# A change to a kernel

A Trainium2 kernel in Tile. Each change is traced through the code before it is run; then its result is given, and at the end why.

## The inputs

From the reference program:

~~~python
D_MODEL = 1024
BATCH = 1
SEQ = 1024
DEPTH = 1
N_HEADS = 8
HEAD_DIM = 64
ATTN_WIDTH = N_HEADS * HEAD_DIM
IDX_HEADS = 8
IDX_DIM = 64
TOPK_MAX = 256
Q_BLOCK = 128
CONV_CH = 512
CONV_WIDTH = 31
D_FF = -(-8 * D_MODEL // (3 * 256)) * 256
N_MOD = 6
EPS = 1e-6
kernel_name = "hybrid_dsa_conformer_gated_block"
_drawn_inputs = setup_inputs
def setup_inputs(seed: int = 0) -> dict:
    key = jax.random.key(seed)
    ks = jax.random.split(key, 20)
    n_in = sum(_in_split_sizes())
    def nrm(k, shape, fan_in, gain=1.0):
        return jax.random.normal(k, shape, jnp.float32) * (gain * fan_in ** -0.5)
    def gain_vec(k, shape):
        return 1.0 + 0.02 * jax.random.normal(k, shape, jnp.float32)
    def small(k, shape):
        return 0.02 * jax.random.normal(k, shape, jnp.float32)
    return {
        "x": jax.random.normal(ks[0], (BATCH, SEQ, D_MODEL), jnp.float32),
        "c": jax.random.normal(ks[1], (BATCH, D_MODEL), jnp.float32),
        "norm_mix_g": gain_vec(ks[2], (DEPTH, D_MODEL)),
        "w_in": nrm(ks[3], (DEPTH, D_MODEL, n_in), D_MODEL),
        "w_dw": nrm(ks[4], (DEPTH, CONV_WIDTH, 1, CONV_CH), CONV_WIDTH),
        "b_dw": small(ks[5], (DEPTH, CONV_CH)),
        "conv_ln_g": gain_vec(ks[6], (DEPTH, CONV_CH)),
        "conv_ln_b": small(ks[7], (DEPTH, CONV_CH)),
        "w_attn_proj": nrm(ks[8], (DEPTH, ATTN_WIDTH, D_MODEL), ATTN_WIDTH),
        "w_conv_proj": nrm(ks[9], (DEPTH, CONV_CH, D_MODEL), CONV_CH),
        "w_out": nrm(ks[10], (DEPTH, D_MODEL, D_MODEL), D_MODEL),
        "norm_ffn_g": gain_vec(ks[11], (DEPTH, D_MODEL)),
        "w_ffn_in": nrm(ks[12], (DEPTH, D_MODEL, 2 * D_FF), D_MODEL),
        "w_ffn_out": nrm(ks[13], (DEPTH, D_FF, D_MODEL), D_FF),
        "w_ada": nrm(ks[14], (DEPTH, D_MODEL, N_MOD * D_MODEL), D_MODEL, 0.5),
        "b_ada": small(ks[15], (DEPTH, N_MOD * D_MODEL)),
        "norm_final_g": gain_vec(ks[16], (D_MODEL,)),
    }
def setup_inputs(seed=0):
    import zlib
    import numpy as np
    out = dict(_drawn_inputs(seed))
    spreads = {}
    factors = {'norm_mix_g': 5.052,
     'b_dw': 8.0,
     'conv_ln_g': 24.801,
     'conv_ln_b': 25.67,
     'norm_ffn_g': 8.0,
     'norm_final_g': 8.029}
    for name, (base, spread) in spreads.items():
        noise = np.random.default_rng([zlib.crc32(name.encode()), seed]).standard_normal(out[name].shape)
        drawn = base * np.exp(spread * noise) if base else spread * noise
        out[name] = __import__('jax').numpy.asarray(drawn.astype(out[name].dtype))
    for name, factor in factors.items():
        out[name] = (out[name] * factor).astype(out[name].dtype)
    return out
~~~

## The kernel

This version passes the check below. Parts that the changes do not touch are left out, as marked.

~~~python
import numpy as np
from collections import deque
from contextlib import ExitStack
import concourse.bass as bass
import concourse.tile as tile
from concourse import mybir
from concourse.masks import make_identity
from concourse._compat import with_exitstack
F32 = mybir.dt.float32
F32R = mybir.dt.float32r
I32 = mybir.dt.int32
AF = mybir.ActivationFunctionType
# ... lines 13 to 15 left out
P = 128
S = 1024
D = 1024
KC = 8
# ... lines 20 to 23 left out
CW = 31
# ... lines 25 to 29 left out
C_UA, C_UG, C_GA, C_GB = 2120, 2632, 3144, 4168
@with_exitstack
def block_kernel(ctx, tc, x, c, norm_mix_g, w_in, w_dw, b_dw, conv_ln_g, conv_ln_b, w_attn_proj,
                 w_conv_proj, w_out, norm_ffn_g, w_ffn_in, w_ffn_out, w_ada, b_ada, norm_final_g, out):
    nc = tc.nc
    v_ = nc.vector
    s_ = nc.scalar
    g_ = nc.gpsimd
    x = x[0]
    out = out[0]
    w_in = w_in[0]
    w_ffn_in = w_ffn_in[0]
    w_ffn_out = w_ffn_out[0]
    w_ada = w_ada[0]
# ... lines 44 to 47 left out
    def nm(base):
        uid[0] += 1
        return f"{base}_{uid[0]}"
    cpool = ctx.enter_context(tc.tile_pool(name="cpool", bufs=1))
    wpool = ctx.enter_context(tc.tile_pool(name="wpool", bufs=2))
    hpool = ctx.enter_context(tc.tile_pool(name="hpool", bufs=2))
    ps1 = ctx.enter_context(tc.tile_pool(name="ps1", bufs=2, space=PSUM))
# ... lines 55 to 58 left out
        return cpool.tile(shape, dt, name=name, tag=name)
    def H(name):
        return hpool.tile([P, KC, 2, 512], F32R, name=nm(name), tag="H")
    def pj():
        return ps1.tile([P, 512], F32, name=nm("pj"), tag="pj", bufs=2)
    def pt():
        return ps1.tile([P, 512], F32, name=nm("pt"), tag="pt", bufs=2)
    def pv():
        return ps1.tile([P, 512], F32, name=nm("pv"), tag="pv", bufs=1)
    def qk():
        return ps1.tile([P, 512], F32, name=nm("qk"), tag="qk", bufs=3)
    def dram(name, shape):
        return dpool.tile(list(shape), F32, name=name, tag=name)
    ident = cst([P, P], "ident")
    make_identity(nc, ident)
    ones = cst([P, 1], "ones")
    g_.memset(ones, 1.0)
    def rsqrt(dst, src, n, scale):
        v = cpool.tile([P, n], F32, name=nm("rv"), tag=f"rv{n}", bufs=2)
        hv = cpool.tile([P, n], F32, name=nm("rh"), tag=f"rh{n}", bufs=2)
        tmp = cpool.tile([P, n], F32, name=nm("rs"), tag=f"rs{n}", bufs=2)
        v_.tensor_scalar(v, src, scale, EPS, op0=ALU.mult, op1=ALU.add)
        v_.tensor_scalar(dst.bitcast(I32), v.bitcast(I32), 1, None, op0=ALU.logical_shift_right)
        v_.tensor_scalar(hv, src, -0.5 * scale, -0.5 * EPS, op0=ALU.mult, op1=ALU.add)
        v_.tensor_scalar(dst.bitcast(I32), dst.bitcast(I32), -1.0, RSQRT_MAGIC, op0=ALU.mult, op1=ALU.add)
        for _ in range(3):
            if n == 1:
                v_.scalar_tensor_tensor(tmp, dst, hv, dst, op0=ALU.mult, op1=ALU.mult)
            else:
                v_.tensor_tensor(tmp, hv, dst, op=ALU.mult)
                v_.tensor_tensor(tmp, tmp, dst, op=ALU.mult)
            v_.scalar_tensor_tensor(dst, tmp, 1.5, dst, op0=ALU.add, op1=ALU.mult)
    def after(ins, prev):
# ... lines 92 to 109 stand in the diff
    off = {}
    FIRST = ("c", "b_ada", "g_mix", "g_ffn", "b_dw")
    pos = 0
    for name, ap, n in (
        ("g_mix", norm_mix_g[0], 8), ("g_ffn", norm_ffn_g[0], 8), ("c", c[0], 8),
        ("b_dw", b_dw[0], 4), ("ln_g", conv_ln_g[0], 4), ("ln_b", conv_ln_b[0], 4), ("b_ada", b_ada[0], 48),
    ):
        eng = nc.scalar if name in FIRST else nc.sync
        eng.dma_start(rows[pos : pos + n, :], ap.rearrange("(r q) -> r q", q=P))
        off[name] = pos
        pos += n
    nrow = pos
    dwrows = rpool.tile([CW * 4, P], F32, name="dwrows", tag="dwrows")
    nc.scalar.dma_start(dwrows, w_dw[0].rearrange("j o (r q) -> (j o r) q", q=P))
    cols = cst([P, nrow], "cols")
    dwc = cst([P, CW * 4], "dwc")
    p_ = pj()
    nc.tensor.transpose(p_[:, :nrow], rows[:nrow, :], ident[:nrow, :nrow])
    v_.tensor_copy(cols, p_[:, :nrow])
    p_ = pj()
    nc.tensor.transpose(p_[:, : CW * 4], dwrows, ident[: CW * 4, : CW * 4])
    v_.tensor_scalar(dwc, p_[:, : CW * 4], 0.5, None, op0=ALU.mult)
    ln_half = cols[:, off["ln_g"] : off["ln_g"] + 8]
    v_.tensor_scalar(ln_half, ln_half, 0.5, None, op0=ALU.mult)
    rstack.close()
    def col(name, i):
        return cols[:, off[name] + i : off[name] + i + 1]
    cact = cst([P, KC], "cact")
    c_col = cols[:, off["c"] : off["c"] + KC]
    s_.activation(cact, c_col, AF.Tanh, scale=0.5)
    v_.scalar_tensor_tensor(cact, cact, 1.0, c_col, op0=ALU.add, op1=ALU.mult)
    v_.tensor_scalar(cact, cact, 0.5, None, op0=ALU.mult)
    mods = cst([P, 48], "mods")
    def norm_tiles(xt, junk):
        n = len(xt)
        ss = cpool.tile([P, n], F32, name=nm("ss"), tag=f"ss{n}", bufs=2)
        rst = cpool.tile([P, n], F32, name=nm("rst"), tag=f"rst{n}", bufs=2)
        for i, t in enumerate(xt):
# ... lines 148 to 158 stand in the diff
            return st_pool.tile(list(shape), F32, name=nm(name), tag=tag, bufs=bufs)
        def load_x(half):
            for t in range(half * 4, half * 4 + 4):
                xt = T("x", "x", 8)
                nc.sync.dma_start(xt, x[t * P : (t + 1) * P, :])
# ... lines 164 to 242 stand in the diff
                for half in range(2):
                    d, p_ = h0[half][:, k], pp[half]
                    nc.tensor.matmul(p_, wh[:, k, :], d[:, 0, :], start=(k == 0), stop=False)
                    nc.tensor.matmul(p_, wh[:, k, :], d[:, 1, :], start=False, stop=False)
# ... lines 247 to 275 stand in the diff
        d = tiles[half][:, k] if not isinstance(tiles[half], list) else tiles[half][k]
        if isinstance(d, tuple):
            return d
        return d[:, 0, :], d[:, 1, :]
    def mm_block(w, rhs, evac, m=P, nk=KC, halves=(0, 1), bank=pj):
        wh, wl = w
        for half in halves:
            p_ = bank()
            for k in range(nk):
                hh, hl = hview(rhs, half, k)
                nc.tensor.matmul(p_[:m], wh[:, k, :], hh, start=(k == 0), stop=False)
                nc.tensor.matmul(p_[:m], wh[:, k, :], hl, start=False, stop=False)
                nc.tensor.matmul(p_[:m], wl[:, k, :], hh, start=False, stop=(k == nk - 1))
            evac(half, p_)
    def mm_steps(load, rhs, evac, m=P, nk=KC, side=0):
        wh, wl = load()
        for half in range(2):
            p_ = pj()
            for k in range(nk):
# ... lines 295 to 297 left out
                nc.tensor.matmul(p_[:m], wl[:, k, :], hh, start=False, stop=(k == nk - 1))
                if k == nk - 1:
                    evac(half, p_)
                yield
        run_side(side)
    def proj(n0, evac, m=P, side=0, places=None):
        return mm_steps(lambda: load_wcols(w_in, n0, m, places=places), h0, evac, m, side=side)
# ... lines 305 to 324 left out
    def drain(gen=None):
        while fillq and (gen is None or gen in fillq):
            step()
        while soon:
            soon.pop(0)[1]()
    def cyc(fs):
        i = 0
        while True:
            yield fs[i % len(fs)]()
            i += 1
    def hs(half):
# ... lines 336 to 341 stand in the diff
    def HT(name, tag, bufs):
        return tpool.tile([P, 512], F32, name=nm(name), tag=tag, bufs=bufs)
    PCOLS = {2: 768, 3: 512, 4: 640, 5: 768, 6: 896, 7: 1024}
    def PB(name, tb):
        return apool.tile([P, PCOLS[tb]], F32, name=nm(name), tag=f"P{tb}", bufs=1)
    def AT(name, tag, shape, dt=F32, bufs=1):
        return apool.tile(list(shape), dt, name=nm(name), tag=tag, bufs=bufs)
    M = [apool.tile([P, (tb + 1) * P], F32, name=f"M{tb}", tag=f"M{tb}") for tb in range(TB)]
    NEARLY, NPOOL, SU, SI, SB, RI = 2, 1, 2, 1, 3, 1.4
    RA, S3, SP = 42.0, 58, 2
    def tap(cc, j):
# ... lines 353 to 388 stand in the diff
            nc.tensor.transpose(pm[:KC, :P], mods[:, seg * 8 : seg * 8 + 8], ident)
# ... lines 390 to 396 stand in the diff
        yield
# ... lines 398 to 405 stand in the diff
        yield
    def side_work():
        yield from rest_mod()
        z, y = (AT(t, "PT", (P, 1024), bufs=2) for t in ("gz", "gy"))
        nc.sync.dma_start(z, z_d[2])
        yield from conv_pool(2, z, y, 512, S, lambda i: AT("pr", ("osh", "yl")[i % 2], (P, 512)))
    sides = [side_work()]
    def run_side(n):
        for _ in range(n):
            next(sides[0], None)
    y_d = [dram(f"y{i}", (P, S)) for i in range(4)]
    z_d = [dram(f"z{i}", (P, S)) for i in range(4)]
    zs = []
    for cc in range(4):
        sg = [HT("usig", "sg", 3) for _ in range(2)]
        z = QT("z", dt=F32)
        def evac_g(half, p_):
            s_.activation(sg[half], p_, AF.Tanh, scale=0.5)
        def evac_a(half, p_):
            v_.scalar_tensor_tensor(z[:, hs(half)], sg[half], 1.0, p_, op0=ALU.add, op1=ALU.mult)
        if cc == 0:
            w_next = load_wcols(w_in, C_UG + P, places=[QT("wq") for _ in range(2)])
# ... lines 428 to 430 left out
        else:
            for n0, ev in ((C_UG, evac_g), (C_UA, evac_a)):
                if cc == 1 and n0 == C_UG:
                    fillq.append(mm_steps(lambda: w_next, h0, ev, side=SU))
                else:
                    places = [QT("wq") for _ in range(2)] if cc == 1 else None
                    fillq.append(proj(n0 + cc * P, ev, side=SU, places=places))
                drain()
        zs.append(z)
        if cc >= NEARLY:
            nc.scalar.dma_start(z_d[cc], z)
    def conv_tiles(cc):
        z, y = AT("cz", "cz", (P, 1024)), AT("cy", "cy", (P, 1024))
        nc.sync.dma_start(z, z_d[cc])
        return z, y
    def dconv(cc, z, y, end=S, prev=None):
        first = v_.tensor_scalar(y[:, :end], z[:, :end], tap(cc, CW - 1), col("b_dw", cc), op0=ALU.mult, op1=ALU.add)
        if prev is not None:
            after(first, prev)
        for lo in range(0, end, 512):
            hi = lo + 512
            for sft in range(1, CW):
                a = max(lo, sft)
                v_.scalar_tensor_tensor(y[:, a:hi], z[:, a - sft : hi - sft], tap(cc, CW - 1 - sft), y[:, a:hi],
                                        op0=ALU.mult, op1=ALU.add)
        nc.scalar.dma_start(y_d[cc][:, :end], y[:, :end])
# ... lines 457 to 459 left out
    def stack_k(half, src, hh, ll):
        sl = hs(half)
        s_.activation(hh[0:64, sl], src, AF.Copy)
        s_.activation(hh[64:128, sl], src, AF.Copy)
        v_.tensor_tensor(ll[0:64, sl], src, hh[0:64, sl].bitcast(F32), op=ALU.subtract)
        v_.tensor_tensor(ll[64:128, sl], src, hh[0:64, sl].bitcast(F32), op=ALU.subtract)
    def evac_ki(half, p_):
        stack_k(half, p_[0:64, :], KHH, KLL)
        v_.tensor_copy(wiT[0:8, hs(half)], p_[64:72, :])
    wi = cst([P, TB, 8], "wi")
    fillq.append(proj(C_KI, evac_ki, m=72, side=1))
    drain()
    def stack_q(half, p_, r, q, scale):
        sl = hs(half)
        o = 64 - r
        s_.activation(q[r : r + 64, sl], p_[r : r + 64, :], AF.Copy, scale=scale)
        v_.scalar_tensor_tensor(q[o : o + 64, sl], p_[r : r + 64, :], scale, q[r : r + 64, sl].bitcast(F32),
                                op0=ALU.mult, op1=ALU.subtract)
    def parts(L):
        return [(0, L)] if L <= 512 else [(0, L // 2), (L // 2, L)]
    def qk_mm(q, hh, ll, tb):
        res = [(qk(), a, b) for a, b in parts((tb + 1) * P)]
        for kt, st in ((hh, True), (ll, False)):
# ... lines 483 to 486 left out
    def proj_qi(jb):
        QSI[jb] = qs = [QT("QSI") for _ in range(2)]
# ... lines 489 to 491 left out
        yield from proj(C_QI + jb * P, evac_qi, side=1)
    sga_d = [dram(f"sga{i}", (P, S)) for i in range(KC)]
    sgb_d = [dram(f"sgb{i}", (P, S)) for i in range(KC)]
    o_d = [dram(f"o{i}", (P, S)) for i in range(4)]
    q_d = [dram(f"q{i}", (P, S)) for i in range(KC)]
    def gate(n0, dst, side=0):
        def evac(half, p_):
            sg = HT("gsig", "sg", 3)
            s_.activation(sg, p_, AF.Tanh, scale=0.5)
            nc.scalar.dma_start(dst[:, hs(half)], sg)
        return proj(n0, evac, side=side)
    QS, KH, KL, VT = {}, {}, {}, {}
    def proj_q(p):
        QS[p] = qs = [QT("QS") for _ in range(2)]
# ... lines 506 to 508 left out
        yield from proj(C_Q + p * P, evac_q)
    def proj_k(p):
        KH[p], KL[p] = kh, kl = [[QT(n) for _ in range(2)] for n in ("KH", "KL")]
        def evac_k(half, p_):
            sl = hs(half)
            for a in range(2):
                r = a * 64
                hh, ll = kh[a], kl[a]
                s_.activation(hh[r : r + 64, sl], p_[r : r + 64, :], AF.Copy)
                v_.tensor_tensor(ll[r : r + 64, sl], p_[r : r + 64, :], hh[r : r + 64, sl].bitcast(F32),
                                 op=ALU.subtract)
                for t_ in (hh, ll):
                    nc.sync.dma_start(t_[64 - r : 128 - r, sl].bitcast(F32), t_[r : r + 64, sl].bitcast(F32))
        yield from proj(C_K + p * P, evac_k)
    def proj_v(p):
        VT[p] = vt = [QT("V", (P, 4, 2, 2, 64)) for _ in range(2)]
        v32s = []
        def evac_v(half, p_):
            v32 = HT("v32", "sg", 3)
            s_.activation(v32, p_, AF.Copy)
            v32s.append(v32)
        def turn(half):
            v32 = v32s[half]
            t_ = pt()
            for i in range(4):
                nc.tensor.transpose(t_[:, i * P : (i + 1) * P], v32[:, i * P : (i + 1) * P], ident)
            tv = t_.rearrange("p (c h d) -> p c h d", c=4, h=2)
            s_.activation(vt[half][:, :, :, 0, :], tv, AF.Copy)
            v_.tensor_tensor(vt[half][:, :, :, 1, :], tv, vt[half][:, :, :, 0, :].bitcast(F32), op=ALU.subtract)
        for i, _ in enumerate(proj(C_V + p * P, evac_v)):
            yield
            if i == KC + 3:
                turn(0)
        soon.append([6, lambda: turn(1)])
    def gb(n, side=0):
        return gate(C_GB + n * P, sgb_d[n], side)
    qis = [proj_qi(jb) for jb in range(4)]
    fillq += qis + [proj_q(0), proj_k(0), proj_v(0)]
    fillq += [gate(C_GA + n * P, sga_d[n], SB) for n in range(KC)] + [gb(n, SB) for n in range(4)]
    fill(8)
    p_ = pt()
# ... lines 550 to 556 stand in the diff
            L = (tb + 1) * P
            if tb % 2:
                run_side(SI)
            for a in range(2):
                j = jb * 2 + a
                r = PB("relu", tb)
                for t_, c0, c1 in qk_mm(QSI[jb][a], KHH, KLL, tb):
                    s_.activation(r[:, c0:c1], t_[:, : c1 - c0], AF.Relu, scale=64.0 ** -0.5)
                if j == 0:
                    v_.tensor_scalar(M[tb], r[:, :L], wi[:, tb, 0:1], None, op0=ALU.mult)
                else:
                    v_.scalar_tensor_tensor(M[tb], r[:, :L], wi[:, tb, j : j + 1], M[tb], op0=ALU.mult, op1=ALU.add)
                fill(RI)
    for tb in range(2, TB):
        dsl = M[tb][:, tb * P : (tb + 1) * P]
        g_.affine_select(dsl, dsl, pattern=[[-1, P]], compare_op=ALU.is_ge, fill=-BIG, base=0, channel_multiplier=1)
    DD = apool.tile([P, 1024], F32, name="DD", tag="cz", bufs=1)
    g_.iota(DD, pattern=[[1, 1024]], base=-896, channel_multiplier=-1, allow_small_or_imprecise_dtypes=True)
    for tb in range(2):
        L = (tb + 1) * P
        v_.tensor_copy(M[tb], DD[:, (7 - tb) * P : 1024])
        dsl = M[tb][:, tb * P : L]
        g_.affine_select(dsl, dsl, pattern=[[-1, P]], compare_op=ALU.is_ge, fill=-BIG, base=0, channel_multiplier=1)
    for cc in range(NEARLY):
        dconv(cc, zs[cc], AT("cy", "cy", (P, 1024)))
    drain()
    for _ in sides[0]:
        pass
    mod_rows()
    blks = [2, 3, 4, 5, 6, 7]
# ... lines 587 to 598 left out
    for it in range(32):
        bit = 31 - it
        mult = -1.0 if bit == 31 else float(2 ** bit)
        for i in range(nd, nb):
            L = (blks[i] + 1) * P
            jk = PB("jka", blks[i])
            s_.activation(jk[:, :L], M[blks[i]], AF.Sign, scale=-1.0, bias=F[cur][:, i : i + 1],
# ... lines 606 to 622 left out
    for i in range(nd, nb):
# ... lines 624 to 627 left out
        up2 = AT("up2", "o", (P, 1024))
# ... lines 629 to 631 left out
    tl = slice(nd, nb)
# ... lines 633 to 641 left out
    for i, tb in enumerate(blks):
# ... lines 643 to 645 left out
        cum = AT("cum", "o", (P, 1024))
# ... lines 647 to 654 left out
    def ln_load(half, i):
        yls[half, i] = yl = AT("yl", "yl", (P, 4, P)) if i % 2 else HT("yl", "sg", 3).rearrange("p (a b) -> p a b", a=4)
        tb = half * 4 + i
        for cc in range(4):
            nc.sync.dma_start(yl[:, cc, :], y_d[cc][:, tb * P : (tb + 1) * P])
    def ln_stats(half, i):
        if i == 0:
            zn[half] = [AT("zn", t, (P, 1024)) for t in ("cy", "cz")]
        yl = yls[half, i]
        t_ = pt()
        for cc in range(4):
            nc.tensor.transpose(t_[:, cc * P : (cc + 1) * P], yl[:, cc, :], ident)
        zv = zn[half][i // 2][:, (i % 2) * 512 : (i % 2) * 512 + 512]
        s_.activation(zv, t_, AF.Copy)
        st6 = cpool.tile([P, 6], F32, name=nm("st6"), tag="st6", bufs=2)
        mv = cpool.tile([P, 2], F32, name=nm("mv"), tag="mv", bufs=2)
        rs = cpool.tile([P, 1], F32, name=nm("rsd"), tag="rsd", bufs=2)
# ... lines 672 to 674 left out
        v_.tensor_scalar(zv, zv, mv[:, 0:1], rs, op0=ALU.subtract, op1=ALU.mult)
    def ln_back(half, cc):
        t_ = pt()
        for i in range(4):
            o0 = (i % 2) * 512 + cc * P
            nc.tensor.transpose(t_[:, i * P : (i + 1) * P], zn[half][i // 2][:, o0 : o0 + P], ident)
        c32, th = HT("c32", "sg", 3), AT("th", "yl", (P, 512))
        s_.activation(c32, t_, AF.Identity, scale=col("ln_g", cc), bias=col("ln_b", cc))
        s_.activation(th, t_, AF.Tanh, scale=col("ln_g", cc), bias=col("ln_b", cc))
        v_.scalar_tensor_tensor(c32, th, 1.0, c32, op0=ALU.add, op1=ALU.mult)
        nc.scalar.dma_start(c_d[cc][:, hs(half)], c32)
    packs = ([[0], [1, 3], [2]], [[0], [1], [2], [3], [4], [5, 7], [6]])
    pairs = [{} for _ in range(4)]
    groups = [dict(p=p, a=a, half=half) for p in range(4) for a in range(2) for half in range(2)]
    first_ttr = []
    def unit(g, tb):
        p, a, pair = g["p"], g["a"], pairs[g["p"]]
        if not pair:
            for n in ("sums", "mins"):
                pair[n] = cpool.tile([P, TB, 2, 2], F32, name=nm(n), tag=n, bufs=2)
            g_.memset(pair["sums"], 0.0)
        if "pr" not in g:
            if g["half"] == 0:
                t0, t1 = PB("P", 2), PB("P", 3)
                g["pr"] = {0: t0[:, 0:128], 1: t0[:, 128:384], 2: t0[:, 384:768], 3: t1}
            else:
                g["pr"] = {t: PB("P", t) for t in range(4, 8)}
        init = 3.0e38
        res = qk_mm(QS[p][a], KH[p][a], KL[p][a], tb)
        for i, (t_, c0, c1) in enumerate(res):
# ... lines 705 to 707 left out
            first_ttr.append(ttr)
            init = m
        for i, (t_, c0, c1) in enumerate(res):
            s_.activation(g["pr"][tb][:, c0:c1], t_[:, : c1 - c0], AF.Exp, scale=-1.0, bias=m,
                          accum_out=pair["sums"][:, tb, a, i : i + 1])
    def turn_pack(g, pk):
        t_ = pt()
        q0 = 0
        where = {}
        for cch in pk:
            where[cch] = q0
            for tb in range(g["half"] * 4, g["half"] * 4 + 4):
                if tb >= cch:
                    nc.tensor.transpose(t_[:, q0 : q0 + P], g["pr"][tb][:, cch * P : (cch + 1) * P], ident)
                    q0 += P
        PT = AT("PT", "PT", (P, 2, 512), F32R, 2)
        s_.activation(PT[:, 0, :q0], t_[:, :q0], AF.Copy)
        v_.tensor_tensor(PT[:, 1, :q0], t_[:, :q0], PT[:, 0, :q0].bitcast(F32), op=ALU.subtract)
        return PT, where
    def pv_pack(g, pk, PT, where):
        p, a, half, pair = g["p"], g["a"], g["half"], pairs[g["p"]]
        last = pk is packs[half][-1]
        if pk is packs[half][0]:
            g["acc"] = pv()
        acc = g["acc"]
        for cch in pk:
            n = min(4, half * 4 + 4 - cch) * P
            lhs = VT[p][cch // 4][:, cch % 4, a, :, :]
            for e in range(2):
                nc.tensor.matmul(acc[:, 512 - n :], lhs, PT[:, e, where[cch] : where[cch] + n],
                                 start=(cch == 0 and e == 0), stop=(last and cch == pk[-1] and e == 1))
        if last:
            r = a * 64
            if "o" not in pair:
                pair["o"] = AT("o", "o", (P, 1024))
            o = pair["o"]
            t2 = AT("osh", "osh", (P, 512))
            os = o[r : r + 64, hs(half)]
            s_.activation(t2[r : r + 64, :], acc[64 - r : 128 - r, :], AF.Copy)
            s_.activation(os, acc[r : r + 64, :], AF.Copy)
            v_.tensor_tensor(os, os, t2[r : r + 64, :], op=ALU.add)
    def pair_sums(p):
        inv = cpool.tile([P, TB, 2], F32, name=nm("inv"), tag="inv", bufs=2)
        sums = pairs[p]["sums"]
        v_.tensor_tensor(inv, sums[:, :, :, 0], sums[:, :, :, 1], op=ALU.add)
        v_.reciprocal(inv, inv)
        pairs[p]["invr"] = []
        for half in range(2):
            invr = HT("invr", "sg", 3) if half else AT("invr", "osh", (P, 512))
            v_.tensor_copy(invr.rearrange("p (t h d) -> p t h d", t=4, h=2),
                           inv[:, half * 4 : half * 4 + 4, :].unsqueeze(3).to_broadcast([P, 4, 2, 64]))
            pairs[p]["invr"].append(invr)
    def pair_end(p, half):
        o, invr = pairs[p]["o"], pairs[p]["invr"][half]
        t_ = pt()
        for i in range(4):
            nc.tensor.transpose(t_[:, i * P : (i + 1) * P], invr[:, i * P : (i + 1) * P], ident)
        v_.tensor_tensor(o[:, hs(half)], o[:, hs(half)], t_, op=ALU.mult)
# ... lines 766 to 769 left out
    def split_c(half, cc):
        if half and mT[1] is None:
            mT[1] = H("mT")
        cl = AT("cl", ("cy", "cz")[cc % 2], (P, 512))
        nc.sync.dma_start(cl, c_d[cc][:, hs(half)])
        if half:
            hi, lo = (mT[1][:, 2 * cc + e, 0, :] for e in range(2))
        else:
            d = QT("cT", (P, 2, 512))
            hi, lo = d[:, 0, :], d[:, 1, :]
        s_.activation(hi, cl, AF.Copy)
        v_.tensor_tensor(lo, cl, hi.bitcast(F32), op=ALU.subtract)
        cT[half].append((hi, lo))
    def split_2(_, i):
        for e in range(2):
            split_c(i // 2, i % 2 * 2 + e)
    def conv_steps(n):
        if n == 0:
            mT[0] = H("mT")
        sgb = AT("sgb", ("cy", "cz")[n % 2], (P, 1024))
        nc.sync.dma_start(sgb, sgb_d[n])
        def evac_c(half, p_):
            sb = sgb[:, hs(half)]
            v_.scalar_tensor_tensor(sb, sb, 1.0, p_, op0=ALU.add, op1=ALU.mult)
            nc.scalar.dma_start(q_d[n][:, hs(half)], sb)
        yield from mm_steps(lambda: load_wcols(w_cp, n * P, P, 4), cT, evac_c, nk=4)
    beside = [
# ... lines 797 to 799 left out
        [gb(7)] + [conv_steps(n) for n in range(KC)],
# ... lines 801 to 805 left out
    for i in range(4):
        for at, f, half, gap in LN_AT:
            ln_at.setdefault((2, at + gap * i), []).append((f, half, i))
        ln_at[3, 1 + i] = [(split_2, 0, i)]
    def split_o(p, half, place):
        if p < 3:
            ol = HT("ol", "sg", 3)
            nc.sync.dma_start(ol, o_d[p][:, hs(half)])
        else:
            ol = pairs[3]["o"][:, hs(half)]
        if isinstance(place, str):
            d = AT("oT", place, (P, 2, 512), F32R, bufs=2 if place == "PT" else 1)
            hi, lo = d[:, 0, :], d[:, 1, :]
        else:
            hi, lo = (AT("oT", t, (P, 512), F32R) for t in place)
        s_.activation(hi, ol, AF.Copy)
        last_o[0] = v_.tensor_tensor(lo, ol, hi.bitcast(F32), op=ALU.subtract)
        oT[half].append((hi, lo))
    oT, last_o = [[], []], [None]
    o_places = ["M7", ("M3", "M4"), ("M5", "M6"), ("P3", "P4"), "P7", ("P5", "P6"), "PT", "PT"]
    unit_at = ([2, 3, 4], [1, 2, 3, 4])
    held = deque()
# ... lines 828 to 840 left out
    for gi, g in enumerate(groups):
        p, half = g["p"], g["half"]
        if g["a"] == 0 and half == 0:
# ... lines 844 to 847 left out
            if p == 0:
                z3, y3 = conv_tiles(3)
                sides[0] = conv_pool(3, z3, y3, 512, S, lambda i: AT("pr", "yl", (P, 512)))
            if p == 1:
                dconv(3, z3, y3, 512, first_ttr[3])
            if p == 2:
                for _ in sides[0]:
                    pass
# ... lines 856 to 863 left out
        for i, pk in enumerate(packs[half]):
# ... lines 865 to 871 left out
            held.append((g, pk, *turned))
# ... lines 873 to 890 left out
    sF = cst([P, KC], "sF")
    v_.scalar_tensor_tensor(sF, mods[:, 32:40], 1.0, cols[:, off["g_ffn"] : off["g_ffn"] + KC],
# ... lines 893 to 895 left out
    def load_wrows(w, k, hi, lo, grow):
        st = wpool.tile([P, 1024], F32, name=nm("ws"), tag="ws", bufs=2)
        nc.sync.dma_start(st, w[k * P : (k + 1) * P, :])
        after(v_.tensor_tensor(st, st, grow, op=ALU.mult), last_o[0])
        s_.activation(hi, st, AF.Copy)
        g_.tensor_tensor(lo, st, hi.bitcast(F32), op=ALU.subtract)
    def load_row(dst, seg):
        nc.sync.dma_start(dst, rows_d[seg].rearrange("a b -> (a b)").unsqueeze(0).to_broadcast([P, D]))
    def quarter(name):
        return gpool.tile([P, 4, 2, 512], F32R, name=nm(name), tag="qr", bufs=3)
    def E8(name, dt=F32R):
        return gpool.tile([P, 2, 1024], dt, name=nm(name), tag="e8", bufs=1)
    grow_m = AT("gm", "o", (P, 1024))
    load_row(grow_m, 2)
    wo = {}
    d_ap = cyc([pj, pj, qk, qk, qk])
    def load_ap(n):
        return load_wcols(w_ap, n * P, P, 4, st=None if n % 2 else AT("wsp", "P2", (P, 512)))
    w_next = load_ap(0)
    for n in range(KC):
        t_ = AT("sga", ("cy", "cz")[n % 2], (P, 1024))
        nc.sync.dma_start(t_, sga_d[n])
        sga = [t_[:, hs(half)] for half in range(2)]
        q = [AT("q", t, (P, 512)) for t in ("osh", "yl")]
        for half in range(2):
# ... lines 921 to 930 left out
        mm_block(w, oT, evac_m, nk=4, bank=lambda: next(d_ap))
        if n == 7:
            wo[n] = [wpool.tile([P, 1024], F32R, name=nm(t), tag=t, bufs=2) for t in ("wh", "wl")]
# ... lines 934 to 946 left out
    def mm_rows(dst, stat, w, first, last):
        sh, sl = stat
# ... lines 949 to 956 left out
    def wo_norm(tb, xl, d):
# ... lines 958 to 961 left out
        rst = norm_tiles([xl], lambda _: xn)
# ... lines 963 to 965 left out
        half, i = tb // 4, tb % 4
# ... lines 967 to 1011 left out
        st = wpool.tile([P, 1024], F32, name=nm("ws"), tag="ws", bufs=2)
# ... lines 1013 to 1015 left out
        return wpool.tile([P, 2, 512], F32, name=nm(name), tag=tag, bufs=2)
# ... lines 1017 to 1042 left out
        v_.tensor_tensor(e0, b, e1, op=ALU.add)
# ... lines 1044 to 1064 left out
        v_.tensor_tensor(g0, b, e1, op=ALU.add)
        b = next(d_ffn)
        prod(b, r["S3"], T3)
        v_.tensor_tensor(g1, b, g0, op=ALU.add)
        v_.tensor_tensor(e1, b, e1, op=ALU.add)
        b = next(d_ffn)
        prod(b, r["S4"], B22)
        v_.tensor_tensor(g0, b, g0, op=ALU.add)
        s_.activation(g0, g0, AF.Silu)
        v_.tensor_tensor(g1, g1, g0, op=ALU.mult)
        b = next(d_ffn)
        prod(b, r["A22"], T4)
        v_.tensor_tensor(e1, b, e1, op=ALU.add)
        v_.tensor_tensor(e0, e0, e1, op=ALU.mult)
# ... lines 1079 to 1085 left out
        v_.tensor_tensor(s1, a21, a22, op=ALU.add)
        v_.tensor_tensor(s2, s1, a11, op=ALU.subtract)
        v_.tensor_tensor(s3, a11, a21, op=ALU.subtract)
        v_.tensor_tensor(s4, a12, s2, op=ALU.subtract)
# ... lines 1090 to 1094 left out
            st = wpool.tile([P, 1024], F32, name=nm("ws"), tag="ws", bufs=2)
# ... lines 1096 to 1100 left out
        v_.tensor_tensor(t1, b12, b11, op=ALU.subtract)
        v_.tensor_tensor(t2, b22, t1, op=ALU.subtract)
        v_.tensor_tensor(t3, b22, b12, op=ALU.subtract)
        v_.tensor_tensor(t4, b21, t2, op=ALU.subtract)
# ... lines 1105 to 1129 left out
        t_op(v_.tensor_tensor(v, v, u, op=ALU.subtract))
        split_t(T2, v, ts_, v_)
        t_op(v_.tensor_tensor(u, v, b11[0], op=ALU.subtract))
        t_op(v_.tensor_tensor(u, u, b11[1], op=ALU.subtract))
# ... lines 1134 to 1169 left out
        st = W2("sab", tag)
# ... lines 1171 to 1181 left out
        eng.tensor_tensor(lo, st, hi.bitcast(F32), op=ALU.subtract)
# ... lines 1183 to 1187 left out
    def stream(banks, opa, opb, hook=None):
        for j in range(NH2):
            st = load_ab(opa, opb, j)
            hi, lo = SA(), SA()
# ... lines 1192 to 1201 left out
    def sq(y, tb, nh, eng=None):
        jk = F4("jk", (P, 512))
        after(s_.activation(jk, y, AF.Square, accum_out=ssq[:, tb, nh : nh + 1]), last_hi[0])
        (eng or g_).tensor_tensor(y, y, gfin[:, hs(nh)], op=ALU.mult)
    def finish(tb0, n, ys, last=False, first=None):
        ss = cpool.tile([P, n], F32, name=nm("ssf"), tag=f"ss{n}", bufs=2)
        rs = cpool.tile([P, n], F32, name=nm("rsf"), tag=f"rst{n}", bufs=2)
        ins = v_.tensor_tensor(ss, ssq[:, tb0 : tb0 + n, 0], ssq[:, tb0 : tb0 + n, 1], op=ALU.add)
# ... lines 1210 to 1227 left out
        g_.tensor_tensor(y, y, xr, op=ALU.add)
# ... lines 1229 to 1240 left out
        v_.tensor_tensor(y, p[i], y, op=ALU.add)
# ... lines 1242 to 1263 left out
    places = []
    big = H("last")
    e8 = E8("last").rearrange("p a (b c) -> p a b c", b=2)
    places = [big[:, i] for i in range(KC)]
    for _ in range(3):
# ... lines 1269 to 1272 left out
    for j in range(NH2):
        st = load_ab("A22", "T4", j)
        hi, lo = places[2 * j], places[2 * j + 1]
# ... lines 1276 to 1279 left out
        v_.tensor_tensor(y, p[i], y, op=ALU.add)
# ... lines 1281 to 1285 left out
        for j, (hi, lo) in enumerate(parts_):
# ... lines 1287 to 1309 left out
def kernel(**inputs):
# ... lines 1311 to 1314 left out
    for name in _INS:
        a = np.ascontiguousarray(inputs[name])
        arrays[f"in_{name}"] = a
        args.append(nc.dram_tensor(f"in_{name}", a.shape, mybir.dt.from_np(a.dtype), kind="ExternalInput").ap())
    args.append(nc.dram_tensor("out_0", (1, S, D), F32, kind="ExternalOutput").ap())
# ... lines 1320 to 1323 left out
~~~

## The check

Each version is built for the chip and then run in the instruction-level simulator with its race detector on. The run must end, and the outputs must be finite and agree with the reference within bounds. A version can fail by a data race, a semaphore race, a deadlock, NaN or inf, wrong values, a read of memory that it has not written, or a refusal by the build. The simulator fills memory that was never written with NaN and refuses most reads of bytes that still belong to an earlier tile. Tile gives a tile its slot at its first write; tiles of one tag take their slots in the order in which the code first writes them, while other ready work may be reordered; a deadlock over slots is found when the kernel is built.

## Change 1, to the kernel above

~~~diff
--- before.py
+++ after.py
@@ -92,18 +92,18 @@
         tc.add_manual_dep(ins.ins, prev.ins.name,
                           mybir.DependencyInfo(mybir.DependencyClass.NoSync, mybir.DependencyReason.DATA),
                           reason="order")
-    last_lo, last_x = [None], [None]
-    def split_w(st, view, places=None):
+    lo_eng = [g_]
+    def split_w(st, view, places=None, eng=None):
         hi, lo = places or [wpool.tile([P, 1024], F32R, name=nm(t), tag=t, bufs=2) for t in ("wh", "wl")]
         s_.activation(view(hi), view(st), AF.Copy)
-        last_lo[0] = g_.tensor_tensor(view(lo), view(st), view(hi).bitcast(F32), op=ALU.subtract)
+        (eng or lo_eng[0]).tensor_tensor(view(lo), view(st), view(hi).bitcast(F32), op=ALU.subtract)
         return view(hi), view(lo)
-    def load_wcols(w, n0, m=P, nk=KC, places=None, st=None):
+    def load_wcols(w, n0, m=P, nk=KC, places=None, st=None, eng=None):
         if st is None:
             st = wpool.tile([P, 1024], F32, name=nm("ws"), tag="ws", bufs=2)
         view = lambda t: t[:, : nk * m].rearrange("p (k m) -> p k m", m=m)
         nc.sync.dma_start(view(st), w[:, n0 : n0 + m].rearrange("(k p) m -> p k m", p=P))
-        return split_w(st, view, places)
+        return split_w(st, view, places, eng)
     rstack = ExitStack()
     rpool = rstack.enter_context(tc.tile_pool(name="rpool", bufs=1, side="right"))
     rows = rpool.tile([92, P], F32, name="rows", tag="rows")
@@ -148,11 +148,15 @@
             s_.activation(junk(i), t, AF.Square, accum_out=ss[:, i : i + 1])
         rsqrt(rst, ss, n, 1.0 / D)
         return rst
+    def c_wide(pl):
+        t = pl.tile([P, KC, 32], F32, name=nm("c32"), tag="c32", bufs=1)
+        g_.memset(t, 0.0)
+        v_.tensor_copy(t[:, :, 0], cact)
+        return t
     strict = ExitStack()
     h0 = [H("hT") for _ in range(2)]
     sG = cst([P, KC], "sG")
     first_w = []
-    SH_PE = (0,)
     with tc.tile_pool(name="start", bufs=1) as st_pool:
         xs, pieces = [], []
         def T(name, tag, bufs, shape=(P, 1024)):
@@ -164,79 +168,61 @@
                 xs.append(xt)
         def load_piece(q4):
             pair = []
-            for seg in (1, 0):
+            for seg in (0, 1):
                 st = st_pool.tile([P, KC, 256], F32, name=f"wa{q4}_{seg}", tag=f"wa{seg}", bufs=3)
                 c0 = seg * D + q4 * 256
                 nc.sync.dma_start(st, w_ada[:, c0 : c0 + 256].rearrange("(k p) m -> p k m", p=P))
                 pair.append(st)
             pieces.append(pair)
+        c32 = c_wide(st_pool)
         load_x(0)
+        load_piece(0)
         load_x(1)
-        load_piece(0)
-        first_w.append(load_wcols(w_in, C_UG))
         load_piece(1)
-        first_w.append(load_wcols(w_in, C_UA))
+        first_w.append(load_wcols(w_in, C_UG, eng=v_))
         load_piece(2)
+        first_w.append(load_wcols(w_in, C_UA, eng=v_))
         load_piece(3)
         XT = [[T("xT", "xT", 8, (P, 2, 512)) for _ in range(4)] for _ in range(2)]
         def prep_x(half):
             xt = xs[half * 4 : half * 4 + 4]
             rst = norm_tiles(xt, lambda i: XT[half][i].rearrange("p a b -> p (a b)"))
             for i in range(4):
-                ins = (g_ if i % 2 else v_).tensor_scalar(xt[i], xt[i], rst[:, i : i + 1], 0.0, op0=ALU.mult, op1=ALU.add)
-                if i == 2:
-                    last_x[0] = ins
+                v_.tensor_scalar(xt[i], xt[i], rst[:, i : i + 1], 0.0, op0=ALU.mult, op1=ALU.add)
             for k in range(KC):
-                p_ = (pt, qk, pv)[k % 3]()
+                p_ = (pt, qk, pt)[k % 3]()
                 for i in range(4):
                     nc.tensor.transpose(p_[:, i * P : (i + 1) * P], xt[i][:, k * P : (k + 1) * P], ident)
-                if half == 0 and k % 2:
+                if k % 2:
                     v_.tensor_copy(XT[half][k // 2][:, k % 2, :], p_)
                 else:
                     s_.activation(XT[half][k // 2][:, k % 2, :], p_, AF.Copy)
         def prep_mod(q4):
-            pm = pv() if q4 == 3 else pt()
-            places = [xs[q4 + 4][:, i * 256 : i * 256 + 256] for i in range(2)]
-            sc, sh = pieces[q4]
-            def lanes(w):
-                acc = places.pop(0) if q4 > 1 else st_pool.tile([P, 256], F32, name=nm("ac"), tag="ac", bufs=3)
-                for k in range(KC):
-                    if k == 0:
-                        after(v_.tensor_scalar(acc, w[:, k, :], cact[:, k : k + 1], None, op0=ALU.mult), last_x[0])
-                    else:
-                        v_.scalar_tensor_tensor(acc, w[:, k, :], cact[:, k : k + 1], acc, op0=ALU.mult, op1=ALU.add)
-                return acc
-            if q4 in SH_PE:
-                for k in range(KC):
-                    nc.tensor.matmul(pm[0:1, 256:512], cact[:, k : k + 1], sh[:, k, :], start=(k == 0), stop=(k == KC - 1))
-                row = xs[q4][0:1, 0:256]
-                s_.activation(row, pm[0:1, 256:512], AF.Copy)
-                acc, part, one = lanes(sc), row, ones[0:1, :]
-            else:
-                acc, part, one = lanes(sc), lanes(sh), ones
-            sums[q4] = pm, acc, part, one
-        def prep_cols(q4):
-            pm, acc, part, one = sums[q4]
+            pm = pv()
+            for k in range(KC):
+                for a in range(2):
+                    nc.tensor.matmul(pm[32 * a : 32 * a + 32, 0:256], c32[:, k, :], pieces[q4][a][:, k, :],
+                                     start=(k == 0), stop=(k == KC - 1))
+            row = xs[q4][0:64, 0:256]
+            s_.activation(row, pm[0:64, 0:256], AF.Copy)
+            pc = pt()
+            for n in range(2):
+                nc.tensor.transpose(pc[:, n * 64 : n * 64 + 64], row[:, n * P : (n + 1) * P], ident[0:64, 0:64])
+            b0 = off["b_ada"]
+            two = lambda t, o: t[:, o : o + 16].rearrange("p (a n) -> p a n", a=2)[:, :, 2 * q4 : 2 * q4 + 2]
+            v_.tensor_tensor(two(mods, 0), pc[:, 0:128].rearrange("p (n a z) -> p a n z", n=2, a=2)[:, :, :, 0],
+                             two(cols, b0), op=ALU.add)
             ks = slice(2 * q4, 2 * q4 + 2)
-            for n in range(2):
-                ns = slice(n * P, (n + 1) * P)
-                nc.tensor.matmul(pm[:, n : n + 1], acc[:, ns], ones, start=True, stop=True)
-                nc.tensor.matmul(pm[:, 2 + n : 3 + n], part[:, ns], one, start=True, stop=True)
-            for a, seg in enumerate((1, 0)):
-                b0 = off["b_ada"] + seg * 8 + 2 * q4
-                v_.tensor_tensor(mods[:, seg * 8 + 2 * q4 : seg * 8 + 2 * q4 + 2], pm[:, 2 * a : 2 * a + 2],
-                                 cols[:, b0 : b0 + 2], op=ALU.add)
             v_.scalar_tensor_tensor(sG[:, ks], mods[:, 8 + 2 * q4 : 10 + 2 * q4], 1.0,
                                     cols[:, off["g_mix"] + 2 * q4 : off["g_mix"] + 2 * q4 + 2],
                                     op0=ALU.add, op1=ALU.mult)
-        sums = {}
         def prep_h(q4, half):
             for k in (2 * q4, 2 * q4 + 1):
                 xg = XT[half][k // 2][:, k % 2, :]
                 d = h0[half][:, k]
-                g_.tensor_scalar(xg, xg, sG[:, k : k + 1], mods[:, k : k + 1], op0=ALU.mult, op1=ALU.add)
+                v_.tensor_scalar(xg, xg, sG[:, k : k + 1], mods[:, k : k + 1], op0=ALU.mult, op1=ALU.add)
                 s_.activation(d[:, 0, :], xg, AF.Copy)
-                (g_ if k % 2 else v_).tensor_tensor(d[:, 1, :], xg, d[:, 0, :].bitcast(F32), op=ALU.subtract)
+                v_.tensor_tensor(d[:, 1, :], xg, d[:, 0, :].bitcast(F32), op=ALU.subtract)
         first_p = [(pj(), pj()), (qk(), qk())]
         def mm_first(k):
             for (wh, wl), pp in zip(first_w, first_p):
@@ -247,29 +233,14 @@
                     nc.tensor.matmul(p_, wl[:, k, :], d[:, 0, :], start=False, stop=(k == KC - 1))
         strict.enter_context(tc.manual_schedule(engines={nc.tensor.engine}))
         prep_x(0)
-        prep_mod(0)
         prep_x(1)
-        prep_cols(0)
-        prep_h(0, 0)
-        prep_h(0, 1)
-        prep_mod(1)
-        prep_cols(1)
-        prep_mod(2)
-        prep_mod(3)
-        prep_h(1, 0)
-        prep_h(1, 1)
-        mm_first(0)
-        mm_first(1)
-        prep_cols(2)
-        prep_h(2, 0)
-        prep_h(2, 1)
-        mm_first(2)
-        mm_first(3)
-        prep_cols(3)
-        prep_h(3, 0)
-        prep_h(3, 1)
-        mm_first(4)
-        mm_first(5)
+        for q4 in range(4):
+            prep_mod(q4)
+            prep_h(q4, 0)
+            prep_h(q4, 1)
+            if q4:
+                mm_first(2 * q4 - 2)
+                mm_first(2 * q4 - 1)
         mm_first(6)
         mm_first(7)
     def hview(tiles, half, k):
@@ -336,6 +307,7 @@
         return slice(half * 512, half * 512 + 512)
     tstack, astack = ExitStack(), ExitStack()
     tpool = pool(tstack, "tpool")
+    c32 = c_wide(tpool)
     apool = pool(astack, "apool", "right")
     def QT(name, shape=(P, 1024), dt=F32R):
         return tpool.tile(list(shape), dt, name=nm(name), tag="qt", bufs=12)
@@ -353,36 +325,36 @@
         return dwc[:, j * 4 + cc : j * 4 + cc + 1]
     rows_d = {seg: dram(f"modrow{seg}", (KC, P)) for seg in (2, 5)}
     def rest_mod():
-        waiting = []
-        for n, seg in enumerate((3, 4, 2, 5)):
-            acc = AT("macc", ("o", "cz")[n % 2], (P, 1024))
+        for a in (2, 4):
+            pm = pv()
+            def load(k):
+                ts = [AT("mst", t, (P, 1024)) for t in (("P7", "o"), ("cz", "cy"))[k % 2]]
+                for i, t in enumerate(ts):
+                    nc.sync.dma_start(t, w_ada[k * P : (k + 1) * P, (a + i) * D : (a + i + 1) * D])
+                return ts
+            ahead = [load(0), load(1)]
+            yield
+            yield
             for k in range(KC):
-                st = AT("mst", "PT", (P, 1024), bufs=2)
-                nc.sync.dma_start(st, w_ada[k * P : (k + 1) * P, seg * D : (seg + 1) * D])
-                if side_act[0]:
-                    s_.activation(acc if k == 0 else st, st, AF.Copy, scale=cact[:, k : k + 1])
-                else:
-                    ins = g_.tensor_scalar(acc if k == 0 else st, st, cact[:, k : k + 1], 0.0, op0=ALU.mult,
-                                           op1=ALU.add)
-                    after(ins, last_lo[0])
-                if k:
-                    after(g_.tensor_tensor(acc, acc, st, op=ALU.add), last_lo[0])
+                ts = ahead.pop(0)
+                for j in range(4):
+                    nc.tensor.matmul(pm[32 * j : 32 * j + 32, :], c32[:, k, :], ts[j // 2][:, hs(j % 2)],
+                                     start=(k == 0), stop=(k == KC - 1))
+                if k + 2 < KC:
+                    ahead.append(load(k + 2))
                 yield
-                if k == 5 and waiting:
-                    mod_cols(*waiting.pop())
-            waiting.append((seg, acc))
-        for _ in range(3):
+            r_ = HT("mr", "sg", 3)
+            s_.activation(r_, pm, AF.Copy)
             yield
-        mod_cols(*waiting.pop())
-    def mod_cols(seg, acc):
-        pm = pt()
-        for n in range(KC):
-            nc.tensor.matmul(pm[:, n : n + 1], acc[:, n * P : (n + 1) * P], ones[:, 0:1], start=True, stop=True)
-        ms = slice(seg * 8, seg * 8 + 8)
-        v_.tensor_tensor(mods[:, ms], pm[:, :KC], cols[:, off["b_ada"] + seg * 8 : off["b_ada"] + seg * 8 + 8],
-                         op=ALU.add)
-        if seg in rows_d:
-            mrows.append(seg)
+            pc = pt()
+            for n in range(4):
+                nc.tensor.transpose(pc[:, n * P : (n + 1) * P], r_[:, n * P : (n + 1) * P], ident)
+            ms = slice(a * 8, a * 8 + 16)
+            four = lambda t, o: t[:, o : o + 16].rearrange("p (j n) -> p j n", j=4)
+            v_.tensor_tensor(four(mods, a * 8), pc.rearrange("p (n j z) -> p j n z", n=4, j=4)[:, :, :, 0],
+                             four(cols, off["b_ada"] + a * 8), op=ALU.add)
+            yield
+        mrows.extend(rows_d)
     def mod_rows():
         for seg in mrows:
             pm = pt()
@@ -390,7 +362,6 @@
             r_ = HT("mrow", "sg", 3)[:KC, :P]
             s_.activation(r_, pm[:KC, :P], AF.Copy, scale=0.5 if seg == 2 else 1.0)
             nc.scalar.dma_start(rows_d[seg], r_)
-    side_act = [False]
     mrows = []
     def conv_pool(cc, z, y, lo, hi, prs):
         g_.tensor_scalar(y[:, lo:hi], z[:, lo:hi], tap(cc, CW - 1), col("b_dw", cc), op0=ALU.mult, op1=ALU.add)
@@ -398,8 +369,8 @@
         for sft in range(1, CW):
             a = max(lo, sft)
             pr = prs(sft)
-            after(g_.tensor_scalar(pr[:, : hi - a], z[:, a - sft : hi - sft], tap(cc, CW - 1 - sft), 0.0,
-                                   op0=ALU.mult, op1=ALU.add), last_lo[0])
+            g_.tensor_scalar(pr[:, : hi - a], z[:, a - sft : hi - sft], tap(cc, CW - 1 - sft), 0.0,
+                             op0=ALU.mult, op1=ALU.add)
             g_.tensor_tensor(y[:, a:hi], y[:, a:hi], pr[:, : hi - a], op=ALU.add)
             yield
         nc.sync.dma_start(y_d[cc][:, lo:hi], y[:, lo:hi])
@@ -550,7 +521,6 @@
     for tb in range(TB):
         nc.tensor.transpose(p_[:, tb * 8 : tb * 8 + 8], wiT[0:8, tb * P : (tb + 1) * P], ident[0:8, 0:8])
     v_.tensor_scalar(wi, p_[:, :64].rearrange("p (a b) -> p a b", b=8), 8.0 ** -0.5, None, op0=ALU.mult)
-    side_act[0] = False
     for jb in range(4):
         drain(qis[jb])
         for tb in range(2, TB):
~~~

### Trace

1. The hunks, in order.
 - `split_w`/`load_wcols`: `last_lo` goes, and an `eng` argument picks the engine of the `lo` subtraction (tags wh, wl, ws).
 - `c_wide`: new tile [128, 8, 32] F32, tag c32, zeros plus `cact` in column 0.
 - Start pool: segments load in order (0, 1), `ac` goes, and the loads are reordered.
 - `prep_x`: all scaling on VectorE; PSUM sources become pt, qk, pt.
 - `prep_mod`: two column-tiled matmul chains in a pv bank, an ACT copy into `xs[q4]`, two transposes to pt, one add. `prep_cols` goes, and `prep_h` moves to VectorE.
 - The start order becomes one loop over `q4`.
 - `c32 = c_wide(tpool)`.
 - `rest_mod`: the Pool sums become four-way matmuls into pv. Staging uses tags P7, o, cz, cy; evacuation uses sg; transposes use pt.
 - `side_act` and the `last_lo` edges of `conv_pool` go.

2. New operands of `prep_mod`. The stationary `c32[:, k, :]` is 128×32, the moving operand 128×256, and the output partitions are 0–31 and 32–63. Could the interleaved `start=(k == 0)` of a=1 wipe the sum of a=0? The Trainium skill's PSUM page says a first matmul clears bits over the bank in only the quadrants it writes, so two quadrants are independent. The output starts, 0/32 here and 0/32/64/96 in `rest_mod`, are the legal column tiles.

3. Values of `prep_mod`. Row 32a holds segment a, because `pieces[q4]` is now [seg 0, seg 1]; the other rows are zero through the memset. The transpose puts row r of block n at column n*64 + r. The view "(n a z)", with z = 32 and index 0, picks n*64 + 32a. `two(mods, 0)` takes columns 8a + 2q4 + n. Both sides are [128, 2, 2], with one PSUM input. `sG` then reads columns 8 + 2q4, the scale segment, as before.

4. `row = xs[q4][0:64, 0:256]` overwrites x data. Both `prep_x` calls are traced earlier, so the transposes that read `xs[0..3]` precede the ACT write and the tracked write-after-read orders it. Bytes 0:64×256 are fully written before the transposes read them.

5. PSUM slots at the start. `first_p` calls `qk()` twice before `prep_x`, but its first writes come in `mm_first(0)`, after both `prep_x` calls. `prep_x` needs one qk at a time and its evacuations need nothing later. pv takes one `pm` per `q4`, released by the ACT copy. Piece 3 waits for piece 0 (bufs=3), released by `prep_mod(0)`; that load is last in the start sequence, so nothing printed there is held behind it.

6. Removed order edges. `after` adds NoSync order edges only; the data dependencies of `conv_pool` on `y` and `pr` are still tracked. No wait is lost.

7. Space. c32 adds 1024 bytes to tpool. Printed parts: H 65536, wpool ws/wh/wl 24576, qt 49152, sg 6144, c32 1024. In apool, the P tags are 18432, M 18432, cz/cy/o 12288, PT 8192, osh/yl 4096. The sum is 207872 against about 212992 usable, leaving 5120 for cpool. Its printed tiles (ident 512, dwc 496, cols 368, wi 256, sums and mins 512, the rest small) come to a few KiB. Some cpool lines are left out, so the total cannot be formed; it looks tight but not over.

8. `rest_mod` values. Chain j reads `ts[j // 2]` half j % 2, with output at quadrant j. The transposed view `(n j z) -> p j n z` gives [128, 4, 4], matching 16 columns as j*4 + n. Segment a + j//2, block (j%2)*4 + n lands at 8(a + j//2) + 4(j%2) + n, which equals 8a + 4j + n. `mrows.extend(rows_d)` appends 2 and 5, both computed by then.

9. Who else uses the staging tags while `rest_mod` runs? The indexer loop has `r = PB("relu", tb)`, which at tb = 7 takes tag P7, bufs=1. So the question is whether `rest_mod` holds P7 at that point with its reader still ahead in program order.

10. Steps of `rest_mod` for one `a`: call 1 loads 0 (P7, o) and 1 (cz, cy); call 2 idles; call 3 does matmul k=0 and load 2 (P7, o); call 8 does k=5 and load 7; call 10 does k=7; call 11 evacuates; call 12 transposes. For a=4 these are calls 13 to 24. From call 13 to call 20 some P7 load is always outstanding; call 21 does k=6 and frees P7.

11. Calls made before the loop. `run_side(side)` stands after both halves, so once per projection. cc = 1, 2, 3 give 6 projections × SU=2 = 12. `proj(C_KI, ..., side=1)` gives 13, and `drain(qis[0])` gives 14. Lines 428–430, the cc=0 branch, are left out; its projections are `mm_first`, which runs no side work.

12. The loop at jb=0. `fill(RI)` with 1.4 advances `qis[1]` by about 14 of its 16-odd steps before tb=7, so it most likely adds no call. tb=3 gives call 15 (k=0, load 2), tb=5 gives call 16, and tb=7 gives call 17: matmul k=2, then load 4 into P7. The relu tile of tb=7 is traced after that, so its first write waits until matmul k=4 has read load 4. That matmul is call 19, in a later tb.

13. Can the PE reach call 19? tb=7 has L=1024, so `parts` gives two qk banks per `qk_mm`. For a=0 both are held by relus that cannot write P7. For a=1 two more are needed and qk has three, so the second waits for an a=0 relu. `strict.enter_context(tc.manual_schedule(engines={nc.tensor.engine}))` outlives the start block as far as printed, so the PE keeps program order and matmul k=4 stands behind the blocked one. The cycle is: relu → P7 → matmul k=4 → PE order → qk bank → relu.

14. The old code did not meet this: it staged in PT and summed in o and cz, none of which the indexer loop's own relu and score lines write. For cz, `DD` comes after the loop, by which time calls exceed 24. The sg tile `mr` is written at call 23 and read at 24, and the three sg slots drain by DMA, so it closes.

15. Weighing. Data layout, quadrants and tracked orders hold. The ranked fault is the P7 slot cycle, met when the schedule is built. It would vanish if the unseen cc=0 lines ran at least four extra side calls, or if strict PE order ended earlier. The forecast is a deadlock over slots.

Verdict before the run: it deadlocks (chance of passing: 32 in 100).

### Result

The version deadlocked.

~~~text
DeadlockException: Deadlock detected!
Tile sums_936_4987 (needed by I-4989, InstMemset from kernel.py::665) is waiting for a slot of tag 'sums' of pool 'cpool' (bufs=2); all of that tag's slots are held by sums_677_3700, sums_792_4251.
Tile wh_242_1605 (needed by I-1607, InstActivation from kernel.py::98) is waiting for a slot of tag 'wh' of pool 'wpool' (bufs=2); all of that tag's slots are held by wh_154_1215, wh_201_1417.
Tile ws_326_1959 (needed by I-1960, InstDMACopy from kernel.py::105) is waiting for a slot of tag 'ws' of pool 'wpool' (bufs=2); all of that tag's slots are held by ws_241_1603, ws_285_1788.
Tile mst_194_1403 (needed by I-1405, InstDMACopy from kernel.py::333) is waiting for a slot of tag 'cz' of pool 'apool' (bufs=1); all of that tag's slots are held by mst_171_1298.
Tile mst_195_1404 (needed by I-1406, InstDMACopy from kernel.py::333) is waiting for a slot of tag 'cy' of pool 'apool' (bufs=1); all of that tag's slots are held by mst_172_1299.
Tile relu_188_1366 (needed by I-1373, InstActivation from kernel.py::534) is waiting for a slot of tag 'P7' of pool 'apool' (bufs=1); all of that tag's slots are held by mst_186_1362.
Tile mst_207_1442 (needed by I-1444, InstDMACopy from kernel.py::333) is waiting for a slot of tag 'o' of pool 'apool' (bufs=1); all of that tag's slots are held by mst_187_1363.
Tile qk_193_1384 (needed by I-1386, InstMatmult from kernel.py::455) is waiting for a slot of tag 'qk' of pool 'ps1' (bufs=3); all of that tag's slots are held by qk_189_1367, qk_190_1368, qk_192_1383.
If the tiles on a line above must be live at the same time, raise bufs= for their tag or give some of them another tag.
  line 1290, in kernel: with tile.TileContext(nc, **TCKW) as tc:
~~~

## Trying a fix

Steps 12 and 13 found it: relu_188 waits for P7, held by mst_186, while qk_193 waits behind qk_189, qk_190 and qk_192. The staging tag in `load` must be one that the indexer loop never writes; PT is such a tag.

~~~diff
--- before.py
+++ after.py
@@ -329,5 +329,5 @@
             pm = pv()
             def load(k):
-                ts = [AT("mst", t, (P, 1024)) for t in (("P7", "o"), ("cz", "cy"))[k % 2]]
+                ts = [AT("mst", t, (P, 1024), bufs=2 if t == "PT" else 1) for t in (("PT", "o"), ("cz", "cy"))[k % 2]]
                 for i, t in enumerate(ts):
                     nc.sync.dma_start(t, w_ada[k * P : (k + 1) * P, (a + i) * D : (a + i + 1) * D])
~~~

The printed indexer loop writes no tile of PT, o, cz or cy, so each load waits only for matmuls earlier in PE order. PT keeps two slots of 4096 bytes, so space is unchanged. `gz` and `gy` take PT only after the last staging load, whose matmul is already traced. What could still show is a fault hidden by the deadlock: wrong values in the four-quadrant sums, or an omitted line that uses one of these tags. Chance of passing: 82 in 100.

The patched version passed the check.

The run confirms that moving the P7 staging to PT cures the fault and that no deadlock lay behind it; the patched version was not run on a chip. The change's matmuls stay.

"The printed indexer loop writes no tile of PT, o, cz or cy" is false through `run_side`, which reaches `mst`, `gz` and `gy`; its relu and score lines write none. "must" is too strong: finishing the staging before `tb` = 7 also breaks the cycle.

## Why change 1 failed

The rule comes from the code and message: a slot is freed only after its tile's last access, and here that is a reader queued on the tensor engine behind a matmul that waits for a `qk` bank, which only a relu needing a slot of P7 can free.

In the original kernel, staging in PT and sums in o and cz kept side work off every `P{tb}` tag, and Pool read the staged tiles, outside the tensor order.

On a chip. The build stops while the instructions are being ordered, so no program exists and nothing reaches a chip.

The trace in hindsight. The forecast was right, and steps 9 to 13 decided it. The call arithmetic recounts: 6 × 2 + 1 + 1 = 14 calls before the loop, then 15, 16 and 17 at tb = 3, 5 and 7.

Step 14 is false in "the three sg slots drain by DMA": `usig` tiles are released by the VectorE read in `evac_a` and `v32` by transposes, while `gsig` leaves by DMA.

Steps 11 and 12 rested on the left-out cc=0 lines and left-out `fill`. The result settles that P7 was still occupied at tb = 7 and supports tensor order lasting that far; the exact k is not shown.

Step 7 is false in "cols 368": the rows loaded are 8 + 8 + 8 + 4 + 4 + 4 + 48 = 84, so `cols` takes 336 bytes; 368 would need the 92 rows of `rows`. The patched version keeps the same tags and tile sizes and passed, so the space suffices.

To carry over. When side work moves onto an in-order engine and stages through tags that other code uses too, list every tile the interleaved main loop writes under those tags, and check whether the staging tile's last reader is queued behind an instruction that waits, directly or through other slots, for the staging tile's slot.
